# A change to a kernel

A Trainium2 kernel in raw Bass. Each change is traced through the code before it is run; then its result is given, and at the end why.

## The inputs

From the reference program:

~~~python
D_MODEL = 1024
BATCH = 1
SEQ = 512
DEPTH = 2
CHUNK = 64
N_EVEN = (DEPTH + 1) // 2
N_ODD = DEPTH // 2
EPS = 1e-6
POOL_WIDTH = D_MODEL // 2
POOL_WINDOWS = (2, 4, 8, 16)
POOL_N_GROUPS = len(POOL_WINDOWS)
POOL_GROUP = POOL_WIDTH // POOL_N_GROUPS
ATT_HEAD_DIM = 64
ATT_HEADS = (D_MODEL // 2) // ATT_HEAD_DIM
ATT_WIDTH = ATT_HEADS * ATT_HEAD_DIM
ATT_PREV_CHUNKS = 8
REL_CLIP = 256
MIX_IN = POOL_WIDTH + 3 * ATT_WIDTH
MIX_OUT = POOL_WIDTH + ATT_WIDTH
SSM_EXPAND = 2
SSM_D_INNER = SSM_EXPAND * D_MODEL
SSM_HEAD_DIM = 64
SSM_HEADS = SSM_D_INNER // SSM_HEAD_DIM
SSM_GROUPS = 8
SSM_HEADS_PER_GROUP = SSM_HEADS // SSM_GROUPS
SSM_D_STATE = 128
SSM_D_CONV = 4
SSM_CONV_DIM = SSM_D_INNER + 2 * SSM_GROUPS * SSM_D_STATE
SSM_IN = SSM_D_INNER + SSM_CONV_DIM + SSM_HEADS
DT_MIN = 0.001
DT_MAX = 0.1
MOE_GROUPS = 4
MOE_EXPERTS_PER_GROUP = 8
MOE_EXPERTS = MOE_GROUPS * MOE_EXPERTS_PER_GROUP
MOE_TOP_K = 2
MOE_D_FF = D_MODEL // 8
CTX_LEN = 256
GRID_W = 64
def setup_inputs(seed=0):
    out = dict(first_inputs(seed))
    for name, value in second_inputs(seed + 1).items():
        if name != "x":
            out[name + "_2"] = value
    return out
def setup_inputs(seed=0):
    import zlib
    import numpy as np
    out = dict(_drawn_inputs(seed))
    spreads = {}
    factors = {'rel_bias': 3.024,
     'ssm_conv_b': 3.513,
     'moe_b_group': 4.255,
     'moe_b_expert': 4.02,
     'cf_conv_b_2': 8.0,
     'cf_ln_b_2': 8.0,
     'att_sink_2': 8.0}
    for name, (base, spread) in spreads.items():
        noise = np.random.default_rng([zlib.crc32(name.encode()), seed]).standard_normal(out[name].shape)
        drawn = base * np.exp(spread * noise) if base else spread * noise
        out[name] = jnp.asarray(drawn.astype(out[name].dtype))
    for name, factor in factors.items():
        out[name] = (out[name] * factor).astype(out[name].dtype)
    return out
~~~

## The kernel

This version passes the check below. Parts that the changes do not touch are left out, as marked.

~~~python
from contextlib import ExitStack, contextmanager
import concourse.bass as bass
from concourse import mybir
F32 = mybir.dt.float32
ALU = mybir.AluOpType
ACT = mybir.ActivationFunctionType
AX = mybir.AxisListType.X
P = 128
S = 512
L = 256
D = 1024
KD = D // P
EPS = 1e-6
RING = 8
RING2 = 6
BANKS = 8
EXPERTS = 32
LANES = 64
STATIC = EXPERTS // 2
SPARE = (2 * S) // LANES // 2
STEPS = STATIC + SPARE
assert 2 * SPARE * LANES >= 2 * S
# ... lines 23 to 29 stand in the diff
CO = S + 15
VEC_ROWS = [
    ("c", 8), ("norm1_w", 16), ("norm2_w", 16), ("final_norm_w", 8), ("pool_scale", 4), ("c_2", 8),
    ("c_ctx_2", 8), ("norm_w_2", 16), ("final_norm_w_2", 8), ("ssm_norm_w", 16), ("ssm_D", 16), ("pad0", 4),
    ("ada_b", 96), ("cf_conv_b_2", 8), ("cf_ln_w_2", 8), ("cf_ln_b_2", 8), ("ret_gn_w_2", 8),
# ... lines 35 to 44 left out
CONST_COLS = [("ident", P), ("causal", P), ("window", 3 * P), ("rank", 8), ("inv_count", 64), ("sel", 8),
              ("rot", P), ("cos", S), ("sin", S),
              ("dplus", 896), ("dminus", 896), ("to_end", S), ("to_start", S),
              ("prefix", 32), ("thresholds", 7), ("block_no", 2 * SPARE), ("pair_less", 8), ("block_start", STEPS + 1), ("lane", P),
# ... lines 49 to 56 left out
assert CONST_COLS[-9][0] == "prefix"
CONST1_W = CONST["rot"][0]
class Count:
    def __init__(self, eng, key, sems, old, new):
        self.eng, self.key, self.sems, self.old, self.new = eng, key, sems, old, new
        self.n, self.local = {}, {}
        self.loop_name, self.i, self.last = None, None, None
    def landing(self, key, name):
        return self._bump(key, 16, name)
    def step(self, name=None):
        return self._bump(self.key, 1, name)
# ... lines 68 to 70 left out
        at = (key, self.loop_name, book[key])
# ... lines 72 to 77 left out
    def _value(self, at, lag=0):
# ... lines 79 to 81 left out
        base, per, count = self.old.get(("loop", loop, key), (0, 1, 1))
# ... lines 83 to 85 left out
    def at(self, name, lag=0):
        return self._value(self.old[name], lag) if self.old else 1
    def own(self):
        return self._value(self.last)
    def doer(self, name):
        return self.sems(self.old[name][0] if self.old else self.key)
# ... lines 92 to 98 left out
        for key, per in self.local.items():
# ... lines 100 to 103 left out
class Ring:
# ... lines 105 to 117 left out
        per = self.lane.old.get(("ring", loop), RING)
# ... lines 119 to 121 left out
        for start, per, count, loop in self.parts:
# ... lines 123 to 129 left out
    def leave(self, loop, count):
        self.lane.new[("ring", loop)] = self.l
        assert self.l % RING == 0
        self.parts.append((self.n, self.l, count, loop))
        self.n += self.l * count
def program(nc, a, out, upto, old, new):
    ctx = ExitStack()
    with ctx:
        def sb(name, shape, dt=F32):
            return ctx.enter_context(nc.sbuf_tensor(name, shape, dt))
        semaphores = {}
        def sems(key):
            if key not in semaphores:
                semaphores[key] = ctx.enter_context(nc.semaphore(key))
            return semaphores[key]
        xT = sb("xT", [P, KD, S])
        cT = sb("cT", [P, KD, L])
        hT = sb("hT", [P, KD, S + L])
        ring = sb("ring", [P, RING, KD, P])
        vec = sb("vec", [P, VT * P])
        const = sb("const", [P, CONST1_W])
        ones = sb("ones", [P, P])
        cols = sb("cols", [P, 640])
        square = sb("square", [P, 2, S + L])
        rstd = sb("rstd", [P, S + L])
        part_sum = sb("part_sum", [P, 2, 3 * P])
        by_sum = square[:, 0, :].rearrange("p (a n) -> p a n", n=P)
        w_sum = ring[:, RING2:RING, :, :].rearrange("p a k n -> p (a k) n")
        AW = 28672
        arena = sb("arena", [P, AW])
        MODW = AW - 1024
        quad_rows = arena[:, MODW:MODW + S]
        csilu = arena[:, MODW + S:MODW + 2 * S].rearrange("p (v k n) -> p v k n", v=2, k=KD)
        craw = arena[:, MODW - 2 * D:MODW].rearrange("p (t n) -> p t n", t=2)
        psum = ctx.enter_context(nc.psum_tensor("psum", [P, BANKS, S], F32))
        h_dram = [nc.dram_tensor(f"h_dram_{l}", [S, D], F32).ap() for l in range(2)]
# ... lines 166 to 171 stand in the diff
            sems("tensor_done"), sems("scalar_done"), sems("vector_done"), sems("gpsimd_done"))
        vraw_landed, const_landed, xraw_landed, craw_landed = sems("vraw"), sems("const"), sems("xraw"), sems("craw")
        ident_landed = sems("ident_in")
        pool_w_landed, dtb_landed, A_log_landed = sems("pool_w"), sems("dtb"), sems("A_log")
        rw_landed, rb_landed, small_landed = sems("rw"), sems("rb"), sems("small")
        rope_landed, tabs_landed = sems("rope"), sems("tabs")
        acs_out_landed, result_landed = sems("acs_out"), sems("result")
        route_c_landed, h_rows_stored = sems("route_c"), sems("h_rows_stored")
# ... lines 180 to 186 stand in the diff
        bias_landed = [sems(f"bias_{i}") for i in range(2)]
        def V(name, j=0, n=1):
            r = VEC[name] + j
            return vec[:, r:r + n]
        def C(name, lo=0, n=None):
# ... lines 192 to 194 left out
        def col(name, j=0, n=1, rows=P):
            o, w = col_at[name]
            assert j + n <= w
# ... lines 198 to 205 left out
        assert _o <= 640
        class Arena:
            def __init__(self, at=0, end=AW):
                self.at, self.end = at, end
            def take(self, *shape):
                n = 1
                for s in shape:
                    n *= s
                v = arena[:, self.at:self.at + n]
                self.at += n
                assert self.at <= self.end, (self.at, self.end)
                if len(shape) == 2:
                    v = v.rearrange("p (a b) -> p a b", b=shape[1])
                if len(shape) == 3:
                    v = v.rearrange("p (a b c) -> p a b c", b=shape[1], c=shape[2])
                return v
# ... lines 222 to 229 left out
        def hT_res(t):
            return res[:, D * t:D * (t + 1)]
# ... lines 232 to 235 left out
        xraw = m0.take(4, D)
# ... lines 237 to 246 left out
        win = [arena[:, win_at + (S + 16) * i:win_at + (S + 16) * (i + 1)] for i in range(2)]
        mE = Arena()
        rows = mE.take(DEEP, D)
        y_rows = mE.take(DEEP, D)
        at_T = mE.at
        rowsT = mE.take(2, 8, P)
        h_tok = arena[:, 0:4 * D].rearrange("p (a b) -> p a b", b=D)
        y_tok = [h_tok, arena[:, 4 * D:8 * D].rearrange("p (a b) -> p a b", b=D)]
        at_e = mE.at
        e_t = mE.take(2, P)
        e_u = mE.take(2, P)
        hid = mE.take(2, P)
        hidT = mE.take(2, P)
        mW = Arena(at=at_T, end=at_e)
        in_lane = mW.take(8, P)
        slot_of = mW.take(S)
        over = mW.take(S)
        mW = Arena(at=at_e, end=mE.at)
# ... lines 265 to 270 stand in the diff
        in_one = mE.take(8, STEPS)
        in_block = mE.take(8, STEPS)
        in_weight = mE.take(8, STEPS)
# ... lines 274 to 280 stand in the diff
        rt = mE.take(4, 36)
        r1 = mE.take(4, 36)
        r2 = mE.take(4, 36)
        r3 = mE.take(4, 36)
        r4 = mE.take(4, 36)
        rs_ = mE.take(12, 4)
        held_at = MODW - 5 * EW
        assert mE.at <= held_at
        in_thirds = lambda t: [t[:, 0:D], t[:, D:2 * D], t[:, 2 * D:3 * D]]
# ... lines 290 to 301 stand in the diff
        mM = Arena(end=MODW)
        yT = mM.take(16, S)
        g_x = mM.take(2, 2, S)
        g_bc = mM.take(2, S)
        g_cb = mM.take(1280)
# ... lines 307 to 312 left out
        def spare(i):
            return hT[:, 2 * i:2 * i + 2, S:S + L]
        def halves(row):
            return row.rearrange("p (a b) -> p a b", a=2)
        g_z = [spare(0), spare(1)]
        g_t = [spare(2), spare(3)]
# ... lines 319 to 329 left out
        br_free = arena[:, 4 * CW:8 * CW]
        t_at = AW - 3 * 4 * 3 * P
        T_sum = arena[:, t_at:AW].rearrange("p (t k n) -> p t k n", t=3, k=4)
# ... lines 333 to 383 left out
        BY_ORDER = (3, 0, 1, 2)
# ... lines 385 to 433 left out
        def jobname(*x):
            return ("job",) + x
# ... lines 436 to 459 left out
        def _(eng):
            pe = Count(eng, "tensor_done", sems, old, new)
            slots = Ring(pe)
            held = {}
            st = {"j": 0, "l": 0, "names": []}
            def job(*name):
                name = jobname(*name)
                if pe.loop_name is None:
                    b = st["j"] % BANKS
                    st["j"] += 1
                    if b in held:
                        eng.wait_ge(pe.doer(("free",) + held[b]), pe.at(("free",) + held[b]))
# ... lines 472 to 485 left out
            def take(name=None):
                slot, use, _, _ = slots.next()
                if name is not None:
                    new[("slot", name)] = slot
                    new[("use", name)] = use
                eng.wait_ge(weights_landed[slot], pe.at(("landed",) + use))
                return ring[:, slot], ("freed",) + use
# ... lines 493 to 612 left out
            def moe(l):
# ... lines 614 to 652 left out
                for q in range(8):
                    mm = nc.tensor.matmul(b[:, 0:STEPS], in_lane[:, q, :], in_block[:, q, :], start=(q == 0), stop=(q == 7))
# ... lines 655 to 657 left out
                for q in range(8):
                    mm = nc.tensor.matmul(b[:, 0:STEPS], in_lane[:, q, :], in_weight[:, q, :], start=(q == 0), stop=(q == 7))
# ... lines 660 to 666 left out
                            mm = nc.tensor.transpose(b[:, j * P:(j + 1) * P], rows[:, i % DEEP, k * P:(k + 1) * P], C("ident"))
                        mm.then_inc(tensor_done, pe.step([full, ("rows_used", l, i)]))
                def up(i):
                    s = ORDER[i]
                    for h in range(2):
# ... lines 672 to 678 stand in the diff
                        for h in range(2):
                            mm = nc.tensor.matmul(b[LANES * h:LANES * h + LANES, 0:2 * P], rowsT[:, i % 2, k, LANES * h:LANES * h + LANES],
                                                  step_weights(s, h, 2 * P * k, 2 * P),
                                                  start=(k == 0), stop=(k == KD - 1), skip_group_check=True)
                    mm.then_inc(tensor_done, pe.step(full))
# ... lines 684 to 687 left out
                def down(i):
                    s = ORDER[i]
                    eng.wait_ge(scalar_done, pe.at(("hidT", l, i)))
                    for n in range(2):
                        b, full = job("y", l, i, n)
                        for h in range(2):
                            w0 = 2 * D + S * n
                            mm = nc.tensor.matmul(b[LANES * h:LANES * h + LANES, :], hidT[:, i % 2, LANES * h:LANES * h + LANES],
                                                  step_weights(s, h, w0, S), start=True, stop=True, skip_group_check=True)
                        mm.then_inc(tensor_done, pe.step([full] + ([("step_done", l, s)] if n else [])))
# ... lines 698 to 700 left out
                for i in range(STEPS):
                    if i + 1 < STEPS:
                        up(i + 1)
                    hid_T(i)
                    if i + 2 < STEPS:
# ... lines 706 to 737 left out
            def scoresA(h):
                po, c = 64 * (h % 2), h // 2
                eng.wait_ge(scalar_done, pe.at(("qkA", c)))
                eng.wait_ge(scalar_done, pe.at(("qkA", 4 + c)))
                for t in range(4):
                    b, full = job("scA", h, t)
                    n = P * (t + 1)
                    nc.tensor.matmul(b[:, 0:n], qk[po:po + 64, c, t * P:(t + 1) * P],
                                            qk[po:po + 64, 4 + c, 0:n], start=True, stop=True).then_inc(tensor_done, pe.step(full))
# ... lines 747 to 752 left out
            for h in range(8):
# ... lines 754 to 766 left out
                po = 64 * (h % 2)
# ... lines 768 to 884 left out
            if stage_on(6):
                eng.wait_ge(small_landed, pe.at("small"))
                for l in range(2 if upto > 6 else 1):
# ... lines 888 to 937 left out
                    def att_scores(n, j, z=()):
                        for hh in range(4):
# ... lines 940 to 943 left out
                            po, c = 64 * (h % 2), h // 2
# ... lines 945 to 952 left out
                            nc.tensor.matmul(b[:, 0:L], ql, kd[po:po + 64, j, S:S + L], start=True, stop=True).then_inc(tensor_done, pe.step(full))
# ... lines 954 to 1073 left out
        def _(eng):
            sp = Count(eng, "sync_none", sems, old, new)
            slots = Ring(sp)
            outstanding = {}
            def put(src, dst=None):
                slot, use, before, lag = slots.next()
                if before is not None:
                    eng.wait_ge(tensor_done, sp.at(("freed",) + before, lag=lag))
                to = ring[:, slot] if dst is None else dst(ring[:, slot])
                eng.dma_start(to, src).then_inc(weights_landed[slot], sp.landing(f"weights_{slot}", ("landed",) + use))
            eng.dma_start(const[:, 0:P], a["consts"][:, 0:P]).then_inc(ident_landed, sp.landing("ident_in", "ident"))
            eng.dma_start(vraw, a["vecs"].rearrange("(t p) n -> p t n", p=P)).then_inc(vraw_landed, sp.landing("vraw", "vraw"))
            eng.dma_start(xraw, a["x"].rearrange("b (t p) n -> p (b t) n", p=P)).then_inc(xraw_landed, sp.landing("xraw", "xraw"))
# ... lines 1087 to 1090 left out
            eng.dma_start(const[:, P:], a["consts"][:, P:CONST1_W]).then_inc(const_landed, sp.landing("const", "const"))
# ... lines 1092 to 1094 left out
            for i, c in enumerate(IN_A):
# ... lines 1096 to 1098 left out
                if i == 4:
                    eng.dma_start(craw, a["ctx_2"].rearrange("b (t p) n -> p (b t) n", p=P)).then_inc(craw_landed, sp.landing("craw", "craw"))
# ... lines 1101 to 1104 left out
            def moe(l):
                for e in range(EXPERTS):
                    if e >= HELD:
                        eng.wait_ge(tensor_done, sp.at(("step_done", l, (e - HELD) // 2)))
                    elif e < 2:
                        if e == 0:
                            eng.wait_ge(tensor_done, sp.at(("full",) + jobname("cT", KD - 1)) if l == 0 else sp.at(("step_done", 0, ORDER[-1])))
                    elif e == 2:
# ... lines 1113 to 1130 stand in the diff
                for q in range(4):
                    eng.dma_start(y_tok[0][:, :, 2 * P * q:2 * P * q + 2 * P], y_quarter(l, 0, q)).then_inc(y_back_landed[q], 16)
            if stage_on(2):
                moe(0)
            if stage_on(3):
# ... lines 1136 to 1148 left out
            if stage_on(6):
                for l in range(2 if upto > 6 else 1):
# ... lines 1151 to 1155 left out
                    for one, two in pairs(l):
                        for col_ in (one, two):
# ... lines 1158 to 1160 left out
                            elif col_[0] == "gate":
                                put(block8(w, COL["gates"] + D * col_[3] + P * col_[2]))
                            elif col_[0] == "out2":
# ... lines 1164 to 1166 left out
            for t in range(4):
                eng.wait_ge(scalar_done, sp.at(("res_c", t)))
                eng.dma_start(out[0, t * P:(t + 1) * P, :], hT_res(t)).then_inc(result_landed, sp.landing("result", ("result", t)))
            eng.wait_ge(result_landed, sp.at(("result", 3)))
        @block.scalar
        def _(eng):
            ac = Count(eng, "scalar_done", sems, old, new)
# ... lines 1174 to 1185 left out
                eng.wait_ge(tensor_done, ac.at(("full",) + j))
# ... lines 1187 to 1191 left out
                eng.wait_ge(tensor_done, ac.at(("full",) + j))
# ... lines 1193 to 1216 left out
                    eng.wait_ge(tensor_done, ac.at(("full",) + j))
# ... lines 1218 to 1223 left out
            eng.dma_start(pool_w, a["pool_w"][0].rearrange("g c d -> c g d")).then_inc(pool_w_landed, ac.landing("pool_w", "pool_w"))
            eng.dma_start(col("dtb", rows=32), a["ssm_dt_bias"].rearrange("o h -> h o")).then_inc(dtb_landed, ac.landing("dtb", "dtb"))
            eng.dma_start(col("negA", rows=32), a["ssm_A_log"].rearrange("o h -> h o")).then_inc(A_log_landed, ac.landing("A_log", "A_log"))
            def bias_load(h):
# ... lines 1228 to 1231 left out
                for lo, n in ((0, S - 64), (64, S)):
                    eng.dma_start(bias_s[lo:lo + 64, h % 2, 0:n], a["rel_tiles"][h, lo:lo + 64, 0:n]).then_inc(bias_landed[h % 2], ac.landing(f"bias_{h % 2}", ("biasA", h)))
            def router_load(l):
                eng.dma_start(rw, a["w_router"][l].rearrange("(k p) n -> p k n", p=P)).then_inc(rw_landed, ac.landing("rw", ("rw", l)))
                eng.dma_start(route_c, a["consts"][:, CONST_W - ROUTE_W:CONST_W]).then_inc(route_c_landed, 16)
                eng.dma_start(rb[0:36, :], a["small"][0:1, 36 * l:36 * l + 36].rearrange("o n -> n o")).then_inc(rb_landed, ac.landing("rb", ("rb", l)))
# ... lines 1238 to 1246 left out
            def quad_out(q):
                if q:
                    eng.wait_ge(tensor_done, ac.at(("full",) + jobname("turn", q - 1)))
# ... lines 1250 to 1268 left out
                eng.wait_ge(tensor_done, ac.at(("full",) + j))
# ... lines 1270 to 1282 left out
            for h in range(8):
                for t in range(4):
                    j = jobname("ptA", h, t)
                    eng.wait_ge(tensor_done, ac.at(("full",) + j))
                    if h >= 1:
                        eng.wait_ge(tensor_done, ac.at(("full",) + jobname("oA", h - 1)))
# ... lines 1289 to 1292 left out
                po = 64 * (h % 2)
# ... lines 1294 to 1298 left out
            def moe(l):
                for t in range(4):
# ... lines 1301 to 1303 left out
                    eng.dma_start(h_dram[l][t * P:(t + 1) * P, :], h_tok[:, t, :]).then_inc(h_rows_stored, 16)
# ... lines 1305 to 1310 left out
                        eng.wait_ge(tensor_done, ac.at(("full",) + j))
# ... lines 1312 to 1327 left out
            if stage_on(3):
# ... lines 1329 to 1339 left out
                eng.dma_start(acs_dram, dtT[0:32, 1, :]).then_inc(acs_out_landed, ac.landing("acs_out", "acs_out"))
                def acs_load(h):
# ... lines 1342 to 1345 left out
                    eng.dma_start(acs_b[:, h % 2, :], acs_dram[h:h + 1, :].broadcast_to([P, S])).then_inc(acs_row_landed[h % 2], ac.landing(f"acs_row_{h % 2}", ("acs_row", h)))
# ... lines 1347 to 1357 left out
                    eng.wait_ge(tensor_done, ac.at(("full",) + j))
# ... lines 1359 to 1373 left out
                        eng.wait_ge(tensor_done, ac.at(("full",) + j))
# ... lines 1375 to 1404 left out
                eng.wait_ge(tensor_done, ac.at(("full",) + j))
# ... lines 1406 to 1420 left out
                eng.wait_ge(tensor_done, ac.at(("full",) + j))
# ... lines 1422 to 1428 left out
            if stage_on(6):
# ... lines 1430 to 1465 left out
                    eng.wait_ge(tensor_done, ac.at(("full",) + j))
                    copy(halved(dst, 0, nb), flat(bank(j), nb)).then_inc(scalar_done, ac.step([("free",) + j, name + ("0",)]))
                for l in range(2 if upto > 6 else 1):
# ... lines 1469 to 1474 left out
                    for c in range(4):
# ... lines 1476 to 1482 left out
                            eng.wait_ge(tensor_done, ac.at(("full",) + j))
                            act(cu[:, c % 2, 15 + o:15 + o + w], bank(j)[:, 0:w], ACT.Tanh, scale=0.5).then_inc(scalar_done, ac.step([("free",) + j, ("cf_t", l, c, tag)]))
                        for n, q in ATT_AFTER[c]:
                            to, name = {"att_k": (k_raw, ("k_raw", l)), "att_v": (v_raw, ("v_raw", l)),
# ... lines 1487 to 1506 left out
                            eng.wait_ge(tensor_done, ac.at(("full",) + j))
# ... lines 1508 to 1518 left out
                            eng.wait_ge(tensor_done, ac.at(("full",) + jobname("av", l, *rounds[r - 1])))
# ... lines 1520 to 1527 left out
                                eng.wait_ge(tensor_done, ac.at(("full",) + jn))
# ... lines 1529 to 1533 left out
                        eng.wait_ge(tensor_done, ac.at(("full",) + jn))
# ... lines 1535 to 1642 left out
        def _(eng):
            ve = Count(eng, "vector_done", sems, old, new)
            v = nc.vector
            def ts(out_, in0, s1, s2=None, op0=ALU.mult, op1=None):
                if op1 is None:
                    return v.tensor_scalar(out_, in0, s1, None, op0)
                return v.tensor_scalar(out_, in0, s1, s2, op0, op1)
# ... lines 1650 to 1663 left out
            def w_sums(a, b):
                wa, wb = landed(a), landed(b)
                last = before_sums(a)
                kd_, to = depth(a), sum_tile(a)
# ... lines 1668 to 1673 left out
            def w_sum_4(a, b):
                slot = old.get(("slot", a), 0)
                last = before_sums(a)
                kd_, to = depth(a), sum_tile(a)
# ... lines 1678 to 1681 left out
            def combine(a, b, mid=None):
# ... lines 1683 to 1689 left out
                to = flat(bank(ja0), nb) if dst is None else halved(dst, 0, nb)
# ... lines 1691 to 1699 left out
                to = flat(bank(jb1), nb) if dst_b is None else halved(dst_b, 1, nb)
# ... lines 1701 to 1703 left out
                to = flat(bank(ja1), nb) if dst is None else halved(dst, 1, nb)
# ... lines 1705 to 1721 left out
            def modulated(name, w, scale, shift, src, ctx_part=None):
# ... lines 1723 to 1728 left out
                for k in range(KD + 1):
                    if k < KD:
                        stt(hT[:, k, 0:S], src(k), col("A", k), rstd[:, 0:S]).then_inc(vector_done, ve.step([("hs", name, k)] + ([] if ctx_part else [("rstd_used", name)])))
                    if k >= 1:
                        eng.wait_ge(vector_done, ve.at(("hs", name, k - 1)))
                        ts(hT[:, k - 1, 0:S], hT[:, k - 1, 0:S], shift(k - 1), op0=ALU.add).then_inc(vector_done, ve.step(("h", name, k - 1)))
                if ctx_part:
                    modulated_ctx(name, ctx_part[1])
            def modulated_ctx(name, shift):
                eng.wait_ge(scalar_done, ve.at(("rstd", name, "c")))
                for k in range(KD + 1):
                    if k < KD:
                        stt(hT[:, k, S:S + L], cT[:, k, :], col("A2", k), rstd[:, S:S + L]).then_inc(vector_done, ve.step([("hcs", name, k), ("rstd_used", name)]))
                    if k >= 1:
                        eng.wait_ge(vector_done, ve.at(("hcs", name, k - 1)))
                        ts(hT[:, k - 1, S:S + L], hT[:, k - 1, S:S + L], shift(k - 1), op0=ALU.add).then_inc(vector_done, ve.step(("hc", name, k - 1)))
# ... lines 1745 to 1751 left out
            for i, nm in enumerate(("c", "c_2", "c_ctx_2")):
                eng.wait_ge(scalar_done, ve.at(("tanh_c", i)))
                ts(col("ctmp", 8 * i, 8), col("ctmp", 8 * i, 8), 0.5, 0.5, ALU.mult, ALU.add).then_inc(vector_done, ve.step())
# ... lines 1755 to 1757 left out
            ts(col("Dh", 0, 16), V("ssm_D", 0, 16), 0.5).then_inc(vector_done, ve.step())
            ts(col("nwh", 0, 16), V("ssm_norm_w", 0, 16), 0.5).then_inc(vector_done, ve.step())
            eng.wait_ge(tensor_done, ve.at(("full",) + jobname("xT", KD - 1)))
# ... lines 1761 to 1791 left out
            def pool_out():
                for g in range(4):
                    b, free = full("poolA", g)
                    ts(aT[:, g, :], b, V("pool_scale", g)).then_inc(vector_done, ve.step([free, ("aoutA", g)]))
            def smA(h):
                eng.wait_ge(bias_landed[h % 2], ve.at(("biasA", h)))
                for t in range(4):
                    b, free = full("scA", h, t)
                    n = P * (t + 1)
                    if h >= 2:
                        eng.wait_ge(tensor_done, ve.at(("full",) + jobname("ptA", h - 2, t)))
# ... lines 1803 to 1806 left out
            def nrA(h):
# ... lines 1808 to 1811 left out
                for t in range(4):
                    pr = prob[h % 2][t][:, 0:P * (t + 1)]
                    ts(pr, pr, col("stat", 32 + t)).then_inc(vector_done, ve.step(("probA", h, t)))
# ... lines 1815 to 1840 left out
            def route(l):
                b, free = full("route", l)
                eng.wait_ge(rb_landed, ve.at(("rb", l)))
                ts(logitT[0:36, :], b[0:36, :], rb[0:36, :], op0=ALU.add).then_inc(vector_done, ve.step([free, ("biased", l)]))
# ... lines 1845 to 1854 left out
                ts(r1[:, :, 4:8], r1[:, :, 0:4], 0.0, op0=ALU.is_equal).then_inc(vector_done, ve.step())
# ... lines 1856 to 1903 left out
                ts(over[0:32, :], pos[0:32, :], float(LANES), op0=ALU.is_gt).then_inc(vector_done, ve.step())
# ... lines 1905 to 1912 left out
                ts(e_col[0:32, 3:4], e_col[0:32, 3:4], float(LANES), R("spare_slot", 32), ALU.mult, ALU.add).then_inc(vector_done, ve.step())
# ... lines 1914 to 1916 left out
                ts(slot_of[0:32, :], over[0:32, :], R("first_slot", 32), op0=ALU.add).then_inc(vector_done, ve.step(("slot_of", l)))
                ts(spare_t[0:32, 0, :], R("block_no", 32), e_col[0:32, 2:3], op0=ALU.is_ge).then_inc(vector_done, ve.step(("ended", l)))
# ... lines 1919 to 1925 left out
                tt(passed[:, :, :], place[:, 0, :].unsqueeze(2).broadcast_to([P, 8, STEPS + 1]),
                   R("block_start").unsqueeze(1).broadcast_to([P, 8, STEPS + 1]), ALU.is_ge).then_inc(vector_done, ve.step())
                eng.wait_ge(vector_done, ve.own())
                red(place[:, 1, :], passed[:, :, :], ALU.add).then_inc(vector_done, ve.step())
                tt(in_one[:, :, :], passed[:, :, 0:STEPS], passed[:, :, 1:STEPS + 1], ALU.subtract).then_inc(vector_done, ve.step())
                eng.wait_ge(vector_done, ve.own())
                ts(place[:, 2, :], place[:, 1, :], -float(P), float(P), ALU.mult, ALU.add).then_inc(vector_done, ve.step())
                tt(in_block[:, :, :], in_one[:, :, :], R("pair_less").unsqueeze(2).broadcast_to([P, 8, STEPS]), ALU.mult).then_inc(vector_done, ve.step(("in_block", l)))
# ... lines 1934 to 1939 left out
                ts(block_t[:, 1, :], b[:, 0:STEPS], float(NO_PAIR), op0=ALU.add).then_inc(vector_done, ve.step(free))
                eng.wait_ge(vector_done, ve.own())
                ts(block_t[:, 2, :], block_t[:, 1, :], float(S), -float(S), ALU.is_ge, ALU.mult).then_inc(vector_done, ve.step())
# ... lines 1943 to 1948 left out
                ts(spare_t[:, 1, :], b[:, 0:2 * SPARE], float(P), R("row_no"), ALU.mult, ALU.add).then_inc(vector_done, ve.step(free))
# ... lines 1950 to 1954 left out
                ts(rs_[:, 6, :], rs_[:, 4, :], 1.0, op0=ALU.add).then_inc(vector_done, ve.step())
                eng.wait_ge(vector_done, ve.own())
                tt(rs_[:, 7, :], rs_[:, 5, :], rs_[:, 6, :], ALU.mult).then_inc(vector_done, ve.step())
                eng.wait_ge(vector_done, ve.own())
                v.reciprocal(rs_[:, 8, :], rs_[:, 7, :]).then_inc(vector_done, ve.step())
                eng.wait_ge(vector_done, ve.own())
                tt(rs_[:, 9, :], rs_[:, 8, :], rs_[:, 4, :], ALU.mult).then_inc(vector_done, ve.step())
# ... lines 1962 to 1968 stand in the diff
                def hidden(i):
                    s = ORDER[i]
                    eng.wait_ge(scalar_done, ve.at(("e_t", l, i)))
                    b, free = full("up", l, i)
                    eng.wait_ge(vector_done, ve.own())
                    stt(e_u[:, i % 2, :], e_t[:, i % 2, :], 1.0, b[:, 0:P], ALU.add, ALU.mult).then_inc(vector_done, ve.step())
                    eng.wait_ge(vector_done, ve.own())
                    stt(hid[:, i % 2, :], e_u[:, i % 2, :], w_slot[:, s:s + 1], b[:, P:2 * P], ALU.mult, ALU.mult).then_inc(vector_done, ve.step([free, ("hid", l, i)]))
                hidden(0)
                for i in range(STEPS):
                    if i + 1 < STEPS:
# ... lines 1980 to 1997 left out
            if stage_on(3):
# ... lines 1999 to 2001 left out
                ts(dtT[0:32, 0, :], b[0:32, :], col("dtb", rows=32), op0=ALU.add).then_inc(vector_done, ve.step([free, "dt_v"]))
# ... lines 2003 to 2007 left out
                ts(dtT[0:32, 1, :], dtT[0:32, 0, :], col("negA", rows=32), -1.0, ALU.mult, ALU.mult).then_inc(vector_done, ve.step())
# ... lines 2009 to 2012 left out
                def conv_tap(g, n, tap):
                    b, free = full("ssm", g, n, "x")
                    dst, chunk = ssm_dst(g, n), ssm_chunk(g, n)
                    if tap == 3:
                        if n in ("B", "C") and g >= 1:
                            eng.wait_ge(tensor_done, ve.at(("full",) + jobname("cb", g - 1, 3)))
                        if n in ("x0", "x1") and g >= 2:
                            eng.wait_ge(vector_done, ve.at(("yd", g - 2, int(n[1]))))
                        ts(dst, b, V("ssm_conv_w", 96 + chunk), V("ssm_conv_b", chunk), ALU.mult, ALU.add).then_inc(vector_done, ve.step(("tap", g, n, 3)))
# ... lines 2022 to 2083 left out
                ts(dtTok[:, :, 0:32], bv[:, :, 0:32], 0.5).then_inc(vector_done, ve.step())
# ... lines 2085 to 2146 left out
            if stage_on(5):
# ... lines 2148 to 2155 left out
                for k in range(KD + 1):
                    if k < KD:
                        stt(hT[:, k, 0:S], xT[:, k, :], col("A", k), rstd[:, 0:S]).then_inc(vector_done, ve.step([("hs", name, k), ("rstd_used", name)]))
                    if k >= 1:
                        eng.wait_ge(vector_done, ve.at(("hs", name, k - 1)))
                        ts(hT[:, k - 1, 0:S], hT[:, k - 1, 0:S], M2(0, k - 1), op0=ALU.add).then_inc(vector_done, ve.step(("h", name, k - 1)))
# ... lines 2162 to 2164 left out
            if stage_on(6):
# ... lines 2166 to 2170 left out
                ts(col("lgm", 0, 16), col("lg", 0, 16), -float(P)).then_inc(vector_done, ve.step())
                ts(col("lgp", 0, 16), col("lg", 0, 16), float(P)).then_inc(vector_done, ve.step())
                ts(col("hlb", 0, 8), V("cf_ln_b_2", 0, 8), 0.5).then_inc(vector_done, ve.step())
# ... lines 2174 to 2189 left out
                for l in range(2 if upto > 6 else 1):
# ... lines 2191 to 2208 left out
                    def conv(c, k0=0, k1=32):
                        acc = br[:, 8 + c, 0:w_]
                        for k in range(k0, min(k1, 32)):
                            eng.wait_ge(vector_done, ve.own())
                            if k == 0:
                                ts(acc, cu[:, c % 2, 0:w_], cw(0, c)).then_inc(vector_done, ve.step())
                            elif k < 31:
                                stt(acc, cu[:, c % 2, k:k + w_], cw(k, c), acc, ALU.mult, ALU.add).then_inc(vector_done, ve.step(("cu_free", l, c + 2) if k == 30 else None))
                            else:
                                ts(acc, acc, 0.5, V("cf_conv_b_2", 4 * l + c), ALU.mult, ALU.add).then_inc(vector_done, ve.step(("cf_conv", l, c)))
# ... lines 2219 to 2243 left out
                    def att_max(r, n, j):
# ... lines 2245 to 2251 left out
                                eng.wait_ge(tensor_done, ve.at(("full",) + jobname("pt2", l, 4 * pj + hh, pn, "x")))
# ... lines 2253 to 2264 left out
                        ts(col("stat", 32 * q + 4, 4), col("stat", 32 * q, 4), -1.0).then_inc(vector_done, ve.step())
                        tt(col("stat", 32 * q + 12, 4), sink, col("stat", 32 * q, 4), ALU.subtract).then_inc(vector_done, ve.step(("nm2", l, n, j)))
                    def att_norm(r, n, j):
# ... lines 2268 to 2274 left out
                        for hh in range(4):
                            pr = pr2[q][:, hh, 0:w]
                            ts(pr, pr, col("stat", 32 * q + 20 + hh)).then_inc(vector_done, ve.step(("pr2", l, n, 4 * j + hh)))
# ... lines 2278 to 2291 left out
                    eng.wait_ge(tensor_done, ve.at(("full",) + jobname("pt2", l, 7, x_tiles(l)[-1], "x")))
# ... lines 2293 to 2298 left out
                    if l == 0:
                        eng.wait_ge(tensor_done, ve.at(("full",) + jobname("att_z", l, 0, "x0")))
# ... lines 2301 to 2310 left out
                    def decay(h):
# ... lines 2312 to 2314 left out
                        ts(dstrip, dminus, col("lg", lb)).then_inc(vector_done, ve.step())
# ... lines 2316 to 2338 left out
                    def sc_conv(c):
# ... lines 2340 to 2347 left out
                        ts(y, sc_u[:, c % 2, 0:w_], wv(0)).then_inc(vector_done, ve.step())
# ... lines 2349 to 2411 left out
                    for c in range(4):
                        t_ = br[:, 8 + c, 0:w_]
                        eng.wait_ge(scalar_done, ve.at(("cf_tt", l, c)))
                        ts(t_, t_, -1.0, V("cf_ln_b_2", 4 * l + c), ALU.mult, ALU.add).then_inc(vector_done, ve.step())
# ... lines 2416 to 2423 left out
                    for vv in range(2):
                        ts(col("hg", 8 * vv, 8), M2(2, 0, 8, vv), 0.5).then_inc(vector_done, ve.step())
# ... lines 2426 to 2436 left out
                    def branch_sums(i):
                        at = lambda k0, h: br[:, 4 * i + k0:4 * i + k0 + 2, 0:2 * nbl * P].rearrange("p k (b h n) -> p h k b n", h=2, n=P)[:, h]
                        to = lambda j: T_by[:, j, :, 0:nbl * P].rearrange("p k (b n) -> p k b n", n=P)
# ... lines 2440 to 2442 left out
                        tt(to(0), at(0, 1), at(0, 0), ALU.subtract).then_inc(vector_done, ve.step())
                        eng.wait_ge(vector_done, ve.own())
                        tt(to(1), at(2, 1), to(0), ALU.subtract).then_inc(vector_done, ve.step(("T2", ("by", i), l)))
                        tt(at(0, 1), at(2, 1), at(0, 1), ALU.subtract).then_inc(vector_done, ve.step(("T3", ("by", i), l)))
                        eng.wait_ge(vector_done, ve.own())
                        tt(to(2), at(2, 0), to(1), ALU.subtract).then_inc(vector_done, ve.step(("T4", ("by", i), l)))
# ... lines 2449 to 2451 left out
                    for i in BY_ORDER:
                        branch_sums(i)
                        for c in (0, 2, 4, 6):
# ... lines 2455 to 2461 left out
                            for cc in (c, c + 1):
                                m = n + cc - c
                                eng.wait_ge(scalar_done, ve.at(("mt", l, m)))
                                for tag in "01" if cc == c else "10":
                                    b, free = full("by", l, cc, i, tag)
                                    gate_ = halved(mt[:, m % 4, :], int(tag), nbl)
                                    to = halved(mrg[:, cc, :], int(tag), nbl) if i == BY_ORDER[0] else gate_
                                    stt(to, gate_, 1.0, flat(b, nbl), ALU.add, ALU.mult).then_inc(vector_done, ve.step([free, ("mt_used", l, m)]))
# ... lines 2470 to 2500 left out
        def _(eng):
            po = Count(eng, "gpsimd_done", sems, old, new)
            g = nc.gpsimd
            def moe(l):
                token_limit, pair_limit, row_limit = eng.to_reg(S - 1), eng.to_reg(2 * S - 1), eng.to_reg(EXPERTS * P - 1)
                def fetch(i):
                    if i >= DEEP:
                        eng.wait_ge(tensor_done, po.at(("rows_used", l, i - DEEP)))
                    s, q = ORDER[i], i % DEEP
# ... lines 2510 to 2525 stand in the diff
                    fetch(i)
                eng.wait_ge(vector_done, po.at(("spare_u", l)))
# ... lines 2528 to 2533 stand in the diff
                        fetch(i + DEEP + 2)
                    eng.wait_ge(vector_done, po.at(("y_rows", l, i)))
# ... lines 2536 to 2543 stand in the diff
                moe(1)
def host_constants():
    import numpy as np
    p = np.arange(P)[:, None]
# ... lines 2548 to 2577 left out
    t["spare_slot"] = STATIC * P - LANES - LANES * p
# ... lines 2579 to 2588 left out
    rows = []
# ... lines 2590 to 2594 left out
        elif n in ("cf_conv_w_2a", "cf_conv_w_2b"):
# ... lines 2596 to 2630 left out
~~~

## The check

Each version is built for the chip and then run in the instruction-level simulator with its race detector on. The run must end, and the outputs must be finite and agree with the reference within bounds. A version can fail by a data race, a semaphore race, a deadlock, NaN or inf, wrong values, a read of memory that it has not written, or a refusal by the build. The simulator fills memory that was never written with NaN and refuses most reads of bytes that still belong to an earlier tile. The race detector takes semaphore waits and drains, with what follows from them, as order. Queue order serves between TensorE's matmuls and transposes, except in the row-tile case below; on another engine it does not order a compute instruction's write after an earlier compute instruction's read, whatever the distance. It also counts as data races, when nothing orders them, two engines on one PSUM bank and 32-partition quadrant, reads included; two matmuls from different row tiles of one tiling mode into one bank and quadrant; and two Pool instructions in which different Q7 cores both read or both write the same 16 partitions, the cores being counted from each operand's start partition. A wait on an engine's compute instruction covers its earlier compute instructions. Most reads of SBUF or PSUM bytes last written under another tensor's name are refused, padding included.

## Change 1, to the kernel above

~~~diff
--- before.py
+++ after.py
@@ -23,7 +23,7 @@
 ORDER = [s for j in range(SPARE) for s in (2 * j, 2 * j + 1, STATIC + j)]
 assert sorted(ORDER) == list(range(STEPS))
 EW = 3 * KD * P
-HELD = 7
+HELD = 6
 DEEP = 3
 NO_PAIR = 8192
 CW = 783
@@ -166,6 +166,7 @@
         y_dram = [nc.dram_tensor(f"y_dram_{l}", [2 * S, D], F32).ap() for l in range(2)]
         U32 = mybir.dt.uint32
         pair_u = sb("pair_u", [P, 2, STEPS], U32)
+        w_slot = sb("w_slot", [P, STEPS])[:, :]
         spare_u = sb("spare_u", [P, 2 * SPARE], U32)
         acs_dram = nc.dram_tensor("acs_dram", [32, S], F32).ap()
         tensor_done, scalar_done, vector_done, gpsimd_done = (
@@ -180,7 +181,7 @@
         rows_landed = [sems(f"rows_{i}") for i in range(DEEP)]
         y_stored = [sems(f"y_stored_{i}") for i in range(DEEP)]
         expert_landed = [sems(f"expert_{i}") for i in range(HELD)]
-        spare_landed = [sems(f"spare_{i}") for i in range(2)]
+        spare_landed = [sems(f"spare_{i}") for i in range(4)]
         y_back_landed = [sems(f"y_back_{i}") for i in range(4)]
         weights_landed = [sems(f"weights_{i}") for i in range(RING)]
         acs_row_landed = [sems(f"acs_row_{i}") for i in range(2)]
@@ -265,6 +266,7 @@
         scan_one = mW.take(S)
         pos = mW.take(S)
         logitT = scan_one
+        routed_at = mE.at
         route_c = mE.take(ROUTE_W)
         place = mE.take(3, 8)
         passed = mE.take(8, STEPS + 1)
@@ -274,7 +276,6 @@
         pick = mE.take(2, 4 * 32)
         block_t = mE.take(3, STEPS)
         spare_t = mE.take(2, 2 * SPARE)
-        w_slot = mE.take(STEPS)
         e_col = mE.take(16)
         rw = mE.take(8, 36)
         rb = mE.take(1)
@@ -290,12 +291,14 @@
         held = [in_thirds(arena[:, held_at + EW * i:held_at + EW * (i + 1)]) for i in (3, 4, 0, 1, 2)]
         held.append([ring[:, i].rearrange("p k n -> p (k n)") for i in (RING2, RING2 + 1)]
                     + [square.rearrange("p a n -> p (a n)")[:, 0:D]])
-        held.append([hT[:, 2 * i:2 * i + 2, 0:S] for i in range(3)])
-        spare_w = [ring[:, 3 * i:3 * i + 3, :, :].rearrange("p a k n -> p (a k n)") for i in range(2)]
+        assert routed_at + EW <= held_at
+        spare_tiles = [ring[:, 0:3].rearrange("p a k n -> p (a k n)"), ring[:, 3:6].rearrange("p a k n -> p (a k n)"),
+                       hT[:, 0:6, 0:S], arena[:, routed_at:routed_at + EW]]
+        spare_w = [in_thirds(t) if len(t.shape) == 2 else [t[:, 2 * i:2 * i + 2] for i in range(3)] for t in spare_tiles]
         def y_quarter(l, c, q):
             return y_dram[l][S * c:S * c + S, 2 * P * q:2 * P * q + 2 * P].rearrange("(t p) n -> p t n", p=P)
         def step_thirds(s, h):
-            return held[(2 * s + h) % HELD] if s < STATIC else in_thirds(spare_w[h])
+            return held[(2 * s + h) % HELD] if s < STATIC else spare_w[2 * (s % 2) + h]
         def step_weights(s, h, at, n):
             third, at = step_thirds(s, h)[at // D], at % D
             return third[:, at:at + n] if len(third.shape) == 2 else third[:, at // S, at % S:at % S + n]
@@ -672,7 +675,7 @@
                         if s < STATIC:
                             eng.wait_ge(expert_landed[(2 * s + h) % HELD], pe.at(("expert", l, 2 * s + h)))
                         else:
-                            eng.wait_ge(spare_landed[h], pe.at(("spare", l, s - STATIC, h)))
+                            eng.wait_ge(spare_landed[2 * (s % 2) + h], pe.at(("spare", l, s - STATIC, h)))
                     b, full = job("up", l, i)
                     eng.wait_ge(scalar_done, pe.at(("rowsT", l, i)))
                     for k in range(KD):
@@ -1113,18 +1116,14 @@
                         eng.wait_ge(tensor_done, sp.at(("full",) + jobname("out" + "AM"[l], 0, "x")))
                     elif e == 5:
                         eng.wait_ge(tensor_done, sp.at(("full",) + jobname("route", l)))
-                    elif e == 6:
-                        eng.wait_ge(tensor_done, sp.at(("full",) + jobname("h_tok", l, 3, 1)))
                     w = a[f"moe_w_{l}"][e]
                     to = held[e % HELD]
                     if e % HELD < 5:
                         i = (3, 4, 0, 1, 2)[e % HELD]
                         eng.dma_start(arena[:, held_at + EW * i:held_at + EW * (i + 1)], w).then_inc(expert_landed[e % HELD], sp.landing(f"expert_{e % HELD}", ("expert", l, e)))
-                    elif e % HELD == 5:
+                    else:
                         eng.dma_start(ring[:, RING2:RING2 + 2].rearrange("p s k n -> p (s k n)"), w[:, 0:2 * D]).then_inc(expert_landed[5], sp.landing("expert_5", None))
                         eng.dma_start(to[2], w[:, 2 * D:3 * D]).then_inc(expert_landed[5], sp.landing("expert_5", ("expert", l, e)))
-                    else:
-                        eng.dma_start(hT[:, 0:6, 0:S], w.rearrange("p (k n) -> p k n", n=S)).then_inc(expert_landed[6], sp.landing("expert_6", ("expert", l, e)))
                 eng.wait_ge(tensor_done, sp.at(("step_done", l, ORDER[-1])))
                 for i in range(STEPS - DEEP, STEPS):
                     eng.wait_ge(y_stored[i % DEEP], sp.at(("y_out", l, i)))
@@ -1962,7 +1961,7 @@
                 eng.wait_ge(vector_done, ve.own())
                 tt(in_weight[:, :, :], in_one[:, :, :], rs_[:, 8:10, :].rearrange("p a b -> p (a b)").unsqueeze(2).broadcast_to([P, 8, STEPS]), ALU.mult).then_inc(vector_done, ve.step(("in_weight", l)))
                 b, free = full("w_slots", l)
-                ts(w_slot, b[:, 0:STEPS], 0.5).then_inc(vector_done, ve.step(free))
+                ts(w_slot, b[:, 0:STEPS], 0.5).then_inc(vector_done, ve.step([free, ("w_slot", l)]))
             def moe(l):
                 route(l)
                 loop = f"moe{l}"
@@ -2510,16 +2509,25 @@
                     eng.indirect_dma_start(rows[:, q, :], None, h_dram[l],
                                            bass.IndirectOffsetOnAxis(ap=pair_u[:, 0, s:s + 1], axis=0), bounds_check=token_limit,
                                            oob_is_err=False).then_inc(rows_landed[q], po.landing(f"rows_{q}", ("rows", l, i)))
+                def moe_rows(l, to):
+                    if len(to.shape) == 2:
+                        return a[f"moe_w_{l}"].rearrange("e p n -> (e p) n")
+                    return a[f"moe_w_{l}"].rearrange("e p (k n) -> (e p) k n", n=S)
                 def spare(j):
-                    if j:
-                        eng.wait_ge(tensor_done, po.at(("step_done", l, STATIC + j - 1)))
+                    if j >= 2:
+                        eng.wait_ge(tensor_done, po.at(("step_done", l, STATIC + j - 2)))
+                    elif j:
+                        eng.wait_ge(tensor_done, po.at(("full",) + jobname("h_tok", l, 3, 1)))
+                        eng.wait_ge(vector_done, po.at(("w_slot", l)))
                     else:
                         eng.wait_ge(tensor_done, po.at(("full",) + jobname("out" + "AM"[l], KD - 1, "x")))
                     for h in range(2):
-                        eng.indirect_dma_start(spare_w[h], None, a[f"moe_w_{l}"].rearrange("e p n -> (e p) n"),
+                        q = 2 * (j % 2) + h
+                        to = spare_tiles[q]
+                        eng.indirect_dma_start(to, None, moe_rows(l, to),
                                                bass.IndirectOffsetOnAxis(ap=spare_u[:, 2 * j + h:2 * j + h + 1], axis=0),
                                                bounds_check=row_limit,
-                                               oob_is_err=False).then_inc(spare_landed[h], po.landing(f"spare_{h}", ("spare", l, j, h)))
+                                               oob_is_err=False).then_inc(spare_landed[q], po.landing(f"spare_{q}", ("spare", l, j, h)))
                 eng.wait_ge(h_rows_stored, 64 * (l + 1))
                 eng.wait_ge(vector_done, po.at(("token_u", l)))
                 for i in range(DEEP):
@@ -2528,6 +2536,7 @@
                 spare(0)
                 fetch(DEEP)
                 fetch(DEEP + 1)
+                spare(1)
                 for i in range(STEPS):
                     s, q = ORDER[i], i % DEEP
                     if i + DEEP + 2 < STEPS:
@@ -2536,8 +2545,8 @@
                     eng.indirect_dma_start(y_dram[l], bass.IndirectOffsetOnAxis(ap=pair_u[:, 1, s:s + 1], axis=0),
                                            y_rows[:, q, :], None, bounds_check=pair_limit,
                                            oob_is_err=False).then_inc(y_stored[q], po.landing(f"y_stored_{q}", ("y_out", l, i)))
-                    if s >= STATIC and s + 1 < STEPS:
-                        spare(s + 1 - STATIC)
+                    if s >= STATIC and s + 2 < STEPS:
+                        spare(s + 2 - STATIC)
             if stage_on(2):
                 moe(0)
             if stage_on(4):
~~~

### Trace

1. Inventory, in diff order.
 - `HELD` goes 7 to 6.
 - `w_slot` becomes its own SBUF tensor `[P, STEPS]`.
 - `spare_landed` grows from 2 to 4 semaphores.
 - `routed_at = mE.at` is recorded, and `w_slot` leaves the arena.
 - The `hT` tile leaves `held`. `spare_tiles` has four entries: ring 0:3, ring 3:6, `hT[:, 0:6, 0:S]`, `arena[:, routed_at:routed_at + EW]`.
 - `step_thirds` and the TensorE wait select by `2 * (s % 2) + h`.
 - Sync loses the `e == 6` wait and the `hT` load.
 - Vector names `("w_slot", l)`.
 - Pool gets `moe_rows`, new waits, four tiles, an early `spare(1)`, and a refill two blocks ahead.

2. Constants. `STATIC` = 16, `SPARE` = 1024/64/2 = 8, `STEPS` = 24, `EW` = 3072. `ORDER` is 0, 1, 16, 2, 3, 17, ..., 14, 15, 23.

3. Does the arena assert hold? `rows` is 0..3072, `y_rows` ends at 6144, `rowsT` (2048) at 8192, and `e_t`, `e_u`, `hid`, `hidT` (256 each) at 9216. The `mW` arenas take nothing from `mE`. So `routed_at` = 9216 and the tile ends at 12288. `MODW` = 27648, and `held_at` = 27648 - 15360 = 12288. The assert `routed_at + EW <= held_at` holds with equality, and the tile touches neither `hid`/`hidT` nor held slot 0. The assert `mE.at <= held_at` is only eased.

4. Held experts. The list has five arena slots plus the ring/square one, so six. Expert 0 is in slot 0; e = 6 replaces it after `step_done` (6-6)//2 = 0, the step that used experts 0 and 1. e = 11 replaces expert 5 after step 2, the user of 4 and 5. e = 31 goes to slot 1 and replaces 25 after step 12 (24, 25). TensorE reads `held[(2 * s + h) % HELD]` and waits on the same index. Slot 5 gets two DMAs on `expert_5`; the second carries the name, so the wait covers 32 more. With e = 6 the first branch is taken, so the removed `elif e == 6` could never have run. The `else` sees only `e % HELD == 5`.

5. Does six slots close a cycle? Step 3 needs experts 6 and 7, which need step 0 done. Position 2 is step 16, needing spare block pair 0, which waits only for the mixer's `out` job. The general e waits for a step at least three static steps earlier, so TensorE never waits for a load that waits for its own step.

6. Spare schedule by hand. Before the loop `spare(0)` fills tiles 0 and 1, and `spare(1)` tiles 2 and 3. In the loop s = 16 gives `spare(2)`, which waits for `step_done` 16, the last user of tiles 0 and 1. s = 17 gives `spare(3)` after step 17. s = 21 gives `spare(7)`; s = 22 and 23 give none. All eight pairs are issued once. Since 16 is even, `s % 2` equals `j % 2`, so reader and writer name the same tile and semaphore. `step_done` is attached to the last `down` matmul of the step; its `up` matmuls come earlier, and the Trainium skill (TensorE page) states that matmuls complete in program order.

7. Semaphores. `spare_q` receives one 16 per pair of its parity: 16, 32, 48, 64 in layer 0, then on from there. The next DMA on it is issued only after TensorE passed its wait for the former and finished the step. Two DMAs are never in flight on one of them, so partial counts cannot mix.

8. Can `spare(1)` overwrite live `hT`? Readers are the router matmuls and the `h_tok` transposes. The old load stood behind waits on `route` and on `h_tok` 3,1. The new one waits for `("full",) + jobname("h_tok", l, 3, 1)` and for `w_slot`, and Vector reached `w_slot` only after `full("route", l)`. Both readers are covered. Columns S: onward are outside the tile.

9. Can `spare(1)` overwrite live routing scratch? `w_slot` is the last printed instruction of `route`. It consumes `w_slots`, whose matmuls read `in_weight`; earlier Vector operations and TensorE jobs are covered by it. What outlives it is `pair_u`, `spare_u` and `w_slot`, all separate tensors. `in_lane` sits at 6144 and above, outside the tile. `hidden` reads `w_slot[:, s:s + 1]`, which is why it had to move. The Vector wait depends on nothing from Pool, so Pool cannot deadlock before its loop. Some routing lines are left out; the printed ones show no later reader.

10. After the block. Layer 1 mixer writes to `hT`, ring and arena come after the `y_back` loads that sync issues after `step_done` of `ORDER[-1]` = 23, the last reader of tiles 2 and 3. Where `router_load(1)` is called is not printed; its target lies under `g_x` and `g_bc` of the intervening mixer as well.

11. Shapes. The `hT` tile is `[P, 6, 512]`, and `moe_rows` gives `[4096, 6, 512]` for it, row step 3072, so the index and `row_limit` = 4095 keep their meaning. Its thirds are `[P, 2, 512]`; `step_weights` at 2Pk = 1792 gives third 1, at 768, plane 1, columns 256:512. Down n = 1 gives third 2, plane 1, 0:512. The partition stays in dim 0. Each run is 2 KiB, 768 per DMA. The Trainium skill does not state a limit on dims for this form.

12. What is in a tile whose gather skips rows? `oob_is_err=False` leaves rows unwritten for an unused spare block, if its index is past 4095. Ring 0:6 then holds old weights and `hT` holds h, both finite. The arena tile holds routing scratch, plus whatever the mixer left in gaps. Were those bytes all written earlier? The printed lines do not list the mixer's layout. `e == 0` frees slots 3 and 4 at the start, while slots 0 to 2 have later waits, which suggests the mixer occupies the arena below them, this range included. Finite scratch is harmless where the unused lanes have weight zero, and their output rows are dropped by the bounds check. This stays an open risk rather than a finding.

13. Space and legality. `w_slot` adds 96 bytes, and semaphores rise by one net. Vector writes fp32 from PSUM to SBUF and later reads a `[P, 1]` fp32 scalar, which is legal. Layer 1 rewrites `w_slot` long after layer 0's reads, with many waits on Vector between.

14. Weighing. No printed line gives a race, a cycle or a mismatched index. The riskiest new access is the early gather into the routing scratch, closed by `eng.wait_ge(vector_done, po.at(("w_slot", l)))`. The residual doubts are stale or unwritten bytes in skipped rows, and the three-dimensional gather. The forecast is a pass.

Verdict before the run: it passes the check (chance of passing: 77 in 100).

### Result

The version was refused by the build.

~~~text
AssertionError: indirect_dma_start: the out AP [[6144, 128], [768, 6], [1, 512]] is on the non-indexed side and has 3 dims, but the non-indexed side may have at most two, [partitions, one contiguous run]. For a deeper pattern TRN2 leaves rows unwritten or writes the wrong cells. Merge the free dims (for example `t[:].rearrange("p a b -> p (a b)")`), drop a size-1 dim, or issue one indirect DMA per run.
  line 2499, in program: @block.gpsimd
  line 2551, in _: moe(0)
  line 2539, in moe: spare(1)
  line 2527, in spare: eng.indirect_dma_start(to, None, moe_rows(l, to),
~~~

## Trying a fix

The build refuses `spare(1)` because `spare_tiles[2]` is `hT[:, 0:6, 0:S]`. An `hT` partition has 8 × 768 = 6144 elements, so taking 512 columns from six planes gives the printed `[[6144, 128], [768, 6], [1, 512]]`: three dims on the non-indexed side, where two are allowed. The 256 skipped columns prevent merging. Step 11 checked those shapes without finding this limit. The change's `hT` entry set it off.

A spare tile needs one contiguous run of 3072. Exchanging it with arena held slot 0 keeps six held experts and four spare tiles; `hT` takes plain loads again. Six gathers per tile would also do, but need larger semaphore totals. Rows skipped by unused blocks would likely expose unwritten arena bytes, so both arena tiles are cleared once.

~~~diff
--- before.py
+++ after.py
@@ -289,11 +289,12 @@
         assert mE.at <= held_at
         in_thirds = lambda t: [t[:, 0:D], t[:, D:2 * D], t[:, 2 * D:3 * D]]
-        held = [in_thirds(arena[:, held_at + EW * i:held_at + EW * (i + 1)]) for i in (3, 4, 0, 1, 2)]
+        held = [in_thirds(arena[:, held_at + EW * i:held_at + EW * (i + 1)]) for i in (3, 4, 1, 2)]
         held.append([ring[:, i].rearrange("p k n -> p (k n)") for i in (RING2, RING2 + 1)]
                     + [square.rearrange("p a n -> p (a n)")[:, 0:D]])
+        held.append([hT[:, 2 * i:2 * i + 2, 0:S] for i in range(3)])
         assert routed_at + EW <= held_at
         spare_tiles = [ring[:, 0:3].rearrange("p a k n -> p (a k n)"), ring[:, 3:6].rearrange("p a k n -> p (a k n)"),
-                       hT[:, 0:6, 0:S], arena[:, routed_at:routed_at + EW]]
-        spare_w = [in_thirds(t) if len(t.shape) == 2 else [t[:, 2 * i:2 * i + 2] for i in range(3)] for t in spare_tiles]
+                       arena[:, held_at:held_at + EW], arena[:, routed_at:routed_at + EW]]
+        spare_w = [in_thirds(t) for t in spare_tiles]
         def y_quarter(l, c, q):
             return y_dram[l][S * c:S * c + S, 2 * P * q:2 * P * q + 2 * P].rearrange("(t p) n -> p t n", p=P)
@@ -1115,14 +1116,18 @@
                     elif e == 2:
                         eng.wait_ge(tensor_done, sp.at(("full",) + jobname("out" + "AM"[l], 0, "x")))
+                    elif e == 4:
+                        eng.wait_ge(tensor_done, sp.at(("full",) + jobname("route", l)))
                     elif e == 5:
-                        eng.wait_ge(tensor_done, sp.at(("full",) + jobname("route", l)))
+                        eng.wait_ge(tensor_done, sp.at(("full",) + jobname("h_tok", l, 3, 1)))
                     w = a[f"moe_w_{l}"][e]
                     to = held[e % HELD]
-                    if e % HELD < 5:
-                        i = (3, 4, 0, 1, 2)[e % HELD]
+                    if e % HELD < 4:
+                        i = (3, 4, 1, 2)[e % HELD]
                         eng.dma_start(arena[:, held_at + EW * i:held_at + EW * (i + 1)], w).then_inc(expert_landed[e % HELD], sp.landing(f"expert_{e % HELD}", ("expert", l, e)))
+                    elif e % HELD == 4:
+                        eng.dma_start(ring[:, RING2:RING2 + 2].rearrange("p s k n -> p (s k n)"), w[:, 0:2 * D]).then_inc(expert_landed[4], sp.landing("expert_4", None))
+                        eng.dma_start(to[2], w[:, 2 * D:3 * D]).then_inc(expert_landed[4], sp.landing("expert_4", ("expert", l, e)))
                     else:
-                        eng.dma_start(ring[:, RING2:RING2 + 2].rearrange("p s k n -> p (s k n)"), w[:, 0:2 * D]).then_inc(expert_landed[5], sp.landing("expert_5", None))
-                        eng.dma_start(to[2], w[:, 2 * D:3 * D]).then_inc(expert_landed[5], sp.landing("expert_5", ("expert", l, e)))
+                        eng.dma_start(hT[:, 0:6, 0:S], w.rearrange("p (k n) -> p k n", n=S)).then_inc(expert_landed[5], sp.landing("expert_5", ("expert", l, e)))
                 eng.wait_ge(tensor_done, sp.at(("step_done", l, ORDER[-1])))
                 for i in range(STEPS - DEEP, STEPS):
@@ -2510,8 +2515,4 @@
                                            bass.IndirectOffsetOnAxis(ap=pair_u[:, 0, s:s + 1], axis=0), bounds_check=token_limit,
                                            oob_is_err=False).then_inc(rows_landed[q], po.landing(f"rows_{q}", ("rows", l, i)))
-                def moe_rows(l, to):
-                    if len(to.shape) == 2:
-                        return a[f"moe_w_{l}"].rearrange("e p n -> (e p) n")
-                    return a[f"moe_w_{l}"].rearrange("e p (k n) -> (e p) k n", n=S)
                 def spare(j):
                     if j >= 2:
@@ -2520,4 +2521,7 @@
                         eng.wait_ge(tensor_done, po.at(("full",) + jobname("h_tok", l, 3, 1)))
                         eng.wait_ge(vector_done, po.at(("w_slot", l)))
+                        if l == 0:
+                            g.memset(arena[:, routed_at:held_at + EW], 0.0).then_inc(gpsimd_done, po.step("spare_clear"))
+                            eng.wait_ge(gpsimd_done, po.at("spare_clear"))
                     else:
                         eng.wait_ge(tensor_done, po.at(("full",) + jobname("out" + "AM"[l], KD - 1, "x")))
@@ -2525,5 +2529,5 @@
                         q = 2 * (j % 2) + h
                         to = spare_tiles[q]
-                        eng.indirect_dma_start(to, None, moe_rows(l, to),
+                        eng.indirect_dma_start(to, None, a[f"moe_w_{l}"].rearrange("e p n -> (e p) n"),
                                                bass.IndirectOffsetOnAxis(ap=spare_u[:, 2 * j + h:2 * j + h + 1], axis=0),
                                                bounds_check=row_limit,
~~~

Every gather destination is now `[P, 3072]` in one run. Held indices 4 and 5 keep the route and `h_tok` waits in their former order, and `expert_4` counts both its loads. The clear follows the routing waits and precedes the gathers through `gpsimd_done`. No SBUF or semaphore is added. Left-out accesses to arena slot 0 or routing scratch, and the first use of a Pool step, are the remaining risks; a pass is more likely. Chance of passing: 77 in 100.

The patched version passed the check.

The pass confirms that two-dim tiles cure the refusal; the version was not run on a chip. Four spare tiles, six held experts and the early `spare(1)` stay; only the use of `hT` as a spare tile is given up, and it holds an expert again. "Every gather destination is now `[P, 3072]`" is false: `fetch` gathers into `rows[:, q, :]`, `D` columns wide. That skipped rows expose unwritten bytes was a guess at left-out lines; no run tested the `g.memset` alone.

## Why change 1 failed

The deciding rule comes from the message: on its non-indexed side, `indirect_dma_start` takes partitions and one contiguous run, so that free dims with gaps are refused. Before the change, both spare tiles were ring slots flattened by `rearrange("p a k n -> p (a k n)")`, and the `hT` slice was filled by a plain `eng.dma_start`, which this build accepts with three dims.

On a chip. The build refuses this version, so no program exists and nothing reaches a chip.

The trace in hindsight. Step 11 went wrong. It wrote out the tile as `[P, 6, 512]`, counted 768 runs and settled how TensorE reads them, but did not settle whether the gather takes that form; step 14 left it as a residual doubt and forecast a pass. The printed code gave the warning: the other indirect DMAs had a two-dim SBUF side, and `moe_rows` existed only to serve this new form. `S + L` against `S` showed that the planes could not merge.

Step 4 says that the removed `elif e == 6` could never have run. That holds only with `HELD = 6`; with the earlier `HELD = 7` it ran and guarded the `hT` load.

Step 5 says that spare pair 0 waits only for the mixer's `out` job. That is the only wait inside `spare(0)`; before it, Pool also waits on `h_rows_stored`, `("token_u", l)` and `("spare_u", l)`. The refusal does not turn on this.

Step 12's doubt about rows that a gather skips was reasonable. The patched version clears both arena tiles in layer 0, as a precaution. Whether they held unwritten bytes was not shown by any run.

To carry over. When a change moves the non-indexed side of an `indirect_dma_start` (the destination of a gather, the source of a scatter) to a slice of a larger tile, write out its access pattern with the real strides. If the free dims do not merge into one contiguous run, the build refuses it, even where a plain DMA to the same slice is accepted. Where they do merge, merge them in the code, as the message advises.
